# A change to a kernel

A Trainium2 kernel in raw Bass. Each change is traced through the code before it is run; then its result is given, and at the end why.

## The inputs

From the reference program:

~~~python
D_MODEL = 1024
BATCH = 1
SEQ = 1024
DEPTH = 2
CHUNK = 64
N_MIXERS = 3
HEAD_DIM = 64
ROPE_THETA = 10000.0
NORM_EPS = 1e-6
SWA_HEADS = D_MODEL // HEAD_DIM
SWA_KV_HEADS = SWA_HEADS // 8
SWA_GROUP = SWA_HEADS // SWA_KV_HEADS
SWA_WINDOW = 128
SWA_WINDOW_CHUNKS = SWA_WINDOW // CHUNK
SWA_KEYS = SWA_WINDOW_CHUNKS * CHUNK
SWA_Q_WIDTH = SWA_HEADS * HEAD_DIM
SWA_KV_WIDTH = SWA_KV_HEADS * HEAD_DIM
GMLP_BLOCK = 128
GMLP_WIDTH = 2 * D_MODEL
GMLP_GROUPS = 8
GMLP_GROUP_WIDTH = GMLP_WIDTH // GMLP_GROUPS
SB_HEADS = D_MODEL // HEAD_DIM
SB_BLOCK = 128
MLP_HIDDEN = 4 * D_MODEL
N_SWA_LAYERS = (DEPTH + N_MIXERS - 1) // N_MIXERS
N_GMLP_LAYERS = (DEPTH + N_MIXERS - 2) // N_MIXERS
N_SB_LAYERS = (DEPTH + N_MIXERS - 3) // N_MIXERS
MAX_POS_OFFSET = 4096
kernel_name = 'hybrid_chunk_causal_swa_gmlp_stickbreaking_trunk'
~~~

The reference program's inputs, by name, type and shape:

~~~text
x: float32 [1, 1024, 1024]
c: float32 [1, 1024]
positions: int32 [1, 1024]
norm1_gain: float32 [2, 1024]
norm2_gain: float32 [2, 1024]
mod_w: float32 [2, 1024, 6144]
mod_b: float32 [2, 6144]
swa_w_qkv: float32 [1, 1024, 1280]
swa_q_gain: float32 [1, 64]
swa_k_gain: float32 [1, 64]
swa_sinks: float32 [1, 16]
swa_w_o: float32 [1, 1024, 1024]
gmlp_w_uv: float32 [1, 1024, 4096]
gmlp_v_gain: float32 [1, 2048]
gmlp_w_s: float32 [1, 8, 128, 128]
gmlp_s_bias: float32 [1, 8, 128]
gmlp_w_o: float32 [1, 2048, 1024]
sb_w_qkv: float32 [0, 1024, 3072]
sb_w_o: float32 [0, 1024, 1024]
mlp_w1: float32 [2, 1024, 4096]
mlp_w2: float32 [2, 4096, 1024]
~~~

## The kernel

This version passes the check below. Parts that the changes do not touch are left out, as marked.

~~~python
import concourse.bass as bass
from concourse import mybir
from contextlib import ExitStack
D = 1024
S = 1024
P = 128
KC = D // P
HALF = 512
HEADS, KV, HD = 16, 2, 64
GROUP = HEADS // KV
CHUNK = 64
NCH = S // CHUNK
PAD = CHUNK
HIDDEN = 4 * D
MLP_GROUPS = HIDDEN // D
GWIDTH = 2 * D
VCH = GWIDTH // P
EPS = 1e-6
MAGIC = 12582912.0
TWO_PI_1 = 6.28125
TWO_PI_2 = 0.0019350051879882812
TWO_PI_3 = 3.019915981956753e-07
PI = 3.1415925
TWO_PI = 6.283185307179586
LAG = 3
U_Q, U_K, U_V = 0, KC, KC + 1
U_WO = KC + 2
U_MLP = [U_WO + KC, 0]
U_GV = U_MLP[0] + 2 * KC * MLP_GROUPS
U_GU = U_GV + VCH
U_MLP[1] = U_GU + 2 * 2 * KC
UNITS = U_MLP[1] + 2 * KC * MLP_GROUPS
SHIFT1, SCALE1, GATE1, SHIFT2, SCALE2, GATE2 = range(6)
PARTS = 12
def build(nc, x_in, c_in, pos_in, weights, mod_w, cols, mats, ws_in, bias_in, q_dram, v_dram, out):
    f32, f32r, i32 = mybir.dt.float32, mybir.dt.float32r, mybir.dt.int32
    ALU = mybir.AluOpType
    ACT = mybir.ActivationFunctionType
    X = mybir.AxisListType.X
    ctx = ExitStack()
    with ctx:
        def sb(name, shape, dt=f32, where=ctx):
            return where.enter_context(nc.sbuf_tensor(name, shape, dt))
        def sem(name):
            return ctx.enter_context(nc.semaphore(name))
# ... lines 46 to 64 left out
        with ExitStack() as attn:
            kf = sb("kf", [HD, KV, PAD + S], f32, attn)
            vt = sb("vt", [P, PAD + S], f32, attn)
            v_s = sb("v_s", [P, NCH, P], f32, attn)
            with ExitStack() as rope:
                cos = sb("cos", [P, S], f32, rope)
                sin = sb("sin", [P, S], f32, rope)
                qa = sb("qa", [P, 2, S], f32, rope)
                qb = sb("qb", [P, 2, S], f32, rope)
                oa = sb("oa", [P, 2, S], f32, rope)
                ob = sb("ob", [P, 2, S], f32, rope)
            qf = sb("qf", [HD, 2, HALF], f32, attn)
# ... lines 77 to 96 left out
        pp = [ctx.enter_context(nc.psum_tensor(f"pp{i}", [P, S], f32)) for i in range(4)]
        ngain = lambda n: colt[:, KC * n:KC * n + KC]
        mod_b = lambda part: colt[:, 4 * KC + KC * part:4 * KC + KC * part + KC]
        o = 4 * KC + PARTS * KC
        qgain_a, qgain_b, kgain = (colt[:, o + i:o + i + 1] for i in range(3))
# ... lines 102 to 128 left out
        q_rc, q_rb, q_bc, q_cs = sem("q_rc"), sem("q_rb"), sem("q_bc"), sem("q_cs")
        k_normed, k_swap, k_roped, kf_in = sem("k_normed"), sem("k_swap"), sem("k_roped"), sem("kf_in")
        q_roped, q_out = sem("q_roped"), sem("q_out")
        pads = sem("pads")
# ... lines 133 to 148 left out
        X_WO, X_MLP, X_G = 0, [KC, 7 * KC], 5 * KC
        HID_MLP = [2, 2 + KC * MLP_GROUPS + VCH]
        HID_G = 2 + KC * MLP_GROUPS
        RING_MLP, RING_GV = 2 * KC, 2 * KC + KC * MLP_GROUPS
        def static(*v):
            return all(isinstance(i, int) for i in v)
        def split_count(n, half, k):
            return KC + 2 * KC * (n - 1) + KC * half + k + 1
        def squares(n):
            return (KC, 2 * KC, (2 + MLP_GROUPS) * KC, (4 + MLP_GROUPS) * KC)[n]
        def columns_of(half):
            return slice(HALF * half, HALF * half + HALF)
        block = ctx.enter_context(nc.Block())
        @block.sync
        def _(sp):
            sp.dma_start(cond[:, 0, :], c_in).then_inc(c_ld, 16)
            sp.dma_start(colt[:, :], cols).then_inc(const_in, 16)
            sp.dma_start(ones[:, :], mats[:, 1, :]).then_inc(const_in, 16)
            sp.dma_start(ident[:, :], mats[:, 0, :]).then_inc(const_in, 16)
            sp.dma_start(qa[:, 0, :].bitcast(i32), pos_in).then_inc(pos_s, 16)
            for i in range(4):
                sp.dma_start(x[:, 2 * i:2 * i + 2, :], x_in[:, 2 * i:2 * i + 2, :]).then_inc(x_ld[i], 16)
            for q in range(2 * KC):
                sp.dma_start(mod_first[:, q, :], mod_w[q]).then_inc(mf_in[q], 16)
            for s in range(2):
                sp.dma_start(w_raw[:, s, :, :], weights[s]).then_inc(raw_in[s], 16)
            def load_block(pair, s):
                sp.wait_ge(lo_done, pair * 2 + (s - 1))
                sp.dma_start(w_raw[:, s, :, :], weights[pair * 2 + s]).then_inc(raw_in[s], 16)
            def save_q(j):
                sp.wait_ge(q_roped, j + 1)
                for i in range(4):
                    head = 4 * (j % 2) + i
                    for part, src in ((0, oa), (1, ob)):
                        sp.dma_start(q_dram[:, j // 2, 32 * part:32 * part + 32, head, :].rearrange("n d t -> d n t"),
                                     src[32 * i:32 * i + 32, j % 2, :].rearrange("d (n t) -> d n t", t=CHUNK)).then_inc(q_out, 16)
            with sp.Fori(1, 3) as pair:
                for s in range(2):
                    load_block(pair, s)
            for j in range(3):
                save_q(j)
                for s in range(2):
                    load_block(3 + j, s)
            load_block(6, 0)
            save_q(3)
            sp.wait_ge(k_normed, 1)
            sp.dma_start(qb[0:64, 0, :], qa[64:128, 0, :]).then_inc(k_swap, 16)
            sp.dma_start(qb[64:128, 0, :], qa[0:64, 0, :]).then_inc(k_swap, 16)
            sp.wait_ge(k_roped, 2)
            for g in range(KV):
                for part in range(2):
                    sp.dma_start(kf[32 * part:32 * part + 32, g, PAD:],
                                  oa[64 * part + 32 * g:64 * part + 32 * g + 32, 0, :]).then_inc(kf_in, 16)
            load_block(6, 1)
            def load_q(t, n, g):
                if not static(t) or t >= 2:
                    sp.wait_ge(sc_mm, t - 1)
                sp.dma_start(qf[:, g, :], q_dram[n, g]).then_inc(qf_in[g], 16)
            sp.wait_ge(q_out, 16 * 8 * 4)
            for g in range(KV):
                load_q(g, 0, g)
            with sp.Fori(1, NCH) as n:
                for g in range(KV):
                    load_q(n * 2 + g, n, g)
            with sp.Fori(7, UNITS // 2) as pair:
                for s in range(2):
                    load_block(pair, s)
            for n in range(KC):
                sp.wait_ge(evac[n % 2], (UNITS - KC + n) // 2 + 1)
                sp.dma_start(out[n], x[:, n, :]).then_inc(saved, 16)
            sp.wait_ge(saved, 16 * KC)
        @block.gpsimd
        def _(pool):
            def split_lo(pair, s):
                pool.wait_ge(hi_done, pair * 2 + (s + 1))
                nc.gpsimd.tensor_tensor(out=w_lo[:, s, :, :], in0=w_raw[:, s, :, :],
                                        in1=w_hi[:, s, :, :].bitcast(f32), op=ALU.subtract).then_inc(lo_done, 1)
            nc.gpsimd.memset(kf[:, :, 0:PAD], 0.0).then_inc(pads, 1)
            nc.gpsimd.memset(vt[:, 0:PAD], 0.0).then_inc(pads, 1)
            pool.wait_ge(pads, 2)
            with pool.Fori(0, U_WO // 2 + 1) as pair:
                for s in range(2):
                    split_lo(pair, s)
            def normalise(t, g):
                pool.wait_ge(p_sum, t + 1)
                nc.gpsimd.tensor_tensor(out=pr[:, g, :, 0:P], in0=pr[:, g, :, 0:P],
                                        in1=small[:, g, 3, :].unsqueeze(2).to_broadcast([P, 4, P]),
                                        op=ALU.mult).then_inc(p_norm, 1)
            with pool.Fori(0, NCH) as n:
                for g in range(KV):
                    normalise(n * 2 + g, g)
            with pool.Fori(U_WO // 2 + 1, UNITS // 2) as pair:
                for s in range(2):
                    split_lo(pair, s)
        @block.scalar
        def _(act):
            def split_hi(pair, s):
                act.wait_ge(raw_in[s], pair * 16 + 16)
                if not static(pair) or pair:
                    act.wait_ge(gemm, pair * 2 + (s - 1))
                nc.scalar.activation(w_hi[:, s, :, :], w_raw[:, s, :, :], ACT.Copy).then_inc(hi_done, 1)
            def load_mod(q, slot):
                if not static(q) or q >= 2:
                    act.wait_ge(mt_used, q - 1)
                late = 0 if static(q) and q < RING_MLP else 2 * KC
                act.dma_start(mod_t[:, slot, :], mod_w[q + (2 * KC + late)]).then_inc(mt_in[slot], 16)
            def square(k, s):
                nc.scalar.activation(tmp[:, s, :], x[:, bass.ds(k, 1), :].rearrange("p a s -> p (a s)"),
                                     ACT.Square).then_inc(sq_done, 1)
            def deviations(n, half):
                act.wait_ge(ss_mm, 2 * n + half + 1)
                nc.scalar.activation(root[:, 4 * half:4 * half + 4], pp[2][:, HALF * half:HALF * half + 4], ACT.Sqrt,
                                     bias=eps, scale=1.0 / D).then_inc(sd_done, 1)
            def norm(n):
                act.wait_ge(mod_done, 3 * n + 2)
                with act.Fori(0, KC // 2) as i:
                    for s in range(2):
                        act.wait_ge(t_done, i * 2 + (KC * n + s + 1))
                        nc.scalar.activation(h_hi[:, bass.ds(i * 2 + s, 1), :].rearrange("p a s -> p (a s)"), tmp[:, s, :],
                                             ACT.Identity, bias=mod[:, 3 * n, bass.ds(i * 2 + s, 1)]).then_inc(nh_done, 1)
            def closing(pair, n):
                def square_half(s, half):
                    act.wait_ge(*((evac[s], pair + 1) if half else (xa_done, 2 * n - 1 + s)))
                    nc.scalar.activation(tmp[:, s, columns_of(half)], x[:, KC - 2 + s, columns_of(half)],
                                         ACT.Square).then_inc(sq_done if half else sqa_done, 1)
                def high(k, s, half):
                    act.wait_ge(t_done, k + split_count(n, half, 0))
                    nc.scalar.activation(h_hi[:, bass.ds(k, 1), columns_of(half)].rearrange("p a s -> p (a s)"),
                                         tmp[:, s, columns_of(half)], ACT.Identity,
                                         bias=mod[:, 3 * n, bass.ds(k, 1)]).then_inc(nh_done, 1)
                square_half(0, 0)
                square_half(1, 0)
                deviations(n, 0)
                square_half(0, 1)
                act.wait_ge(gemm, pair * 2 + 1)
                split_hi(pair + 1, 0)
                act.wait_ge(mod_done, 3 * n + 2)
                for k in range(4):
                    high(k, k % 2, 0)
                act.wait_ge(gemm, pair * 2 + 2)
                split_hi(pair + 1, 1)
                square_half(1, 1)
                for k in range(4, 6):
                    high(k, k % 2, 0)
                deviations(n, 1)
                for k in range(6, KC):
                    high(k, k % 2, 0)
                with act.Fori(0, KC // 2) as i:
                    for s in range(2):
                        high(i * 2 + s, s, 1)
            act.wait_ge(c_ld, 16)
            nc.scalar.activation(cond[:, 1, :], cond[:, 0, :], ACT.Exp, scale=-1.0).then_inc(cexp, 1)
            for k in range(KC):
                if k % 2 == 0:
                    act.wait_ge(x_ld[k // 2], 16)
                if k >= 2:
                    act.wait_ge(ss_done, k - 1)
                square(k, k % 2)
            act.wait_ge(const_in, 48)
            for half in range(2):
                deviations(0, half)
            split_hi(0, 0)
            split_hi(0, 1)
            norm(0)
            def head_roots(j, heads):
                act.wait_ge(q_ss, j + 1)
                nc.scalar.activation(root[:, 0:heads * KC], pp[2][:, 0:heads * KC], ACT.Sqrt,
                                     bias=eps, scale=1.0 / HD).then_inc(q_sd, 1)
                act.wait_ge(q_rc, j + 1)
                spread = tmp[:, 1, :].rearrange("p (b r h d) -> p b r h d", b=KC, h=heads, d=HD // 2)
                for r in range(4 // heads):
                    ins = nc.scalar.activation(spread[:, :, r, :, :],
                                               inv[:, 0:heads * KC].rearrange("p (b h) -> p b h", h=heads)
                                               .unsqueeze(3).to_broadcast([P, KC, heads, HD // 2]), ACT.Copy)
                ins.then_inc(q_rb, 1)
            load_mod(0, 0)
            load_mod(1, 1)
            for j in range(4):
                slot = j % 2
                act.wait_ge(gemm, 2 * j + 1)
                split_hi(j + 1, 0)
                if j >= 2:
                    act.wait_ge(q_roped, j - 1)
                nc.scalar.activation(qa[:, slot, :], pp[0][:, :], ACT.Copy).then_inc(evac[0], 1)
                if j:
                    load_mod(4 * j, 0)
                load_mod(4 * j + 2, 0) if j == 0 else load_mod(4 * j + 1, 1)
                act.wait_ge(gemm, 2 * j + 2)
                split_hi(j + 1, 1)
                nc.scalar.activation(qb[:, slot, :], pp[1][:, :], ACT.Copy).then_inc(evac[1], 1)
                if j:
                    act.wait_ge(q_roped, j)
                act.wait_ge(evac[0], j + 1)
                nc.scalar.activation(tmp[:, 0, :], qa[:, slot, :], ACT.Square).then_inc(q_sq, 1)
                act.wait_ge(evac[1], j + 1)
                nc.scalar.activation(tmp[:, 1, :], qb[:, slot, :], ACT.Square).then_inc(q_sq, 1)
                load_mod(4 * j + 3, 1) if j == 0 else load_mod(4 * j + 2, 0)
                if j == 0:
                    act.wait_ge(angle, 1)
                    nc.scalar.activation(cos[:, :], cos[:, :], ACT.Sin).then_inc(trig, 1)
                    nc.scalar.activation(sin[:, :], sin[:, :], ACT.Sin).then_inc(trig, 1)
                head_roots(j, 4)
                if j:
                    load_mod(4 * j + 3, 1)
            act.wait_ge(gemm, U_K + 1)
            act.wait_ge(q_roped, 3)
            nc.scalar.activation(qa[:, 0, :], pp[0][:, :], ACT.Copy).then_inc(evac[0], 1)
            act.wait_ge(q_roped, 4)
            act.wait_ge(evac[0], U_K // 2 + 1)
            nc.scalar.activation(tmp[:, 0, :], qa[:, 0, :], ACT.Square).then_inc(q_sq, 1)
            split_hi(5, 0)
            head_roots(4, KV)
            act.wait_ge(gemm, U_V + 1)
            nc.scalar.activation(vt[:, PAD:], pp[1][:, :], ACT.Copy).then_inc(evac[1], 1)
            split_hi(5, 1)
            for j in range(2):
                act.wait_ge(v_tr, j + 1)
                nc.scalar.activation(v_s[:, KC * j:KC * j + KC, :],
                                     pp[1 - j][:, :].rearrange("p (n c) -> p n c", n=KC), ACT.Copy).then_inc(v_cp, 1)
            def probs_copy(t, g):
                act.wait_ge(p_tr, t + 1)
                if not static(t) or t >= 2:
                    act.wait_ge(pv_mm, t - 1)
                nc.scalar.activation(pt[:, g, :], pp[1][:, HALF * g:HALF * g + HALF], ACT.Copy).then_inc(p_cp, 1)
            def out_high(t, n, g):
                act.wait_ge(pv_mm, t + 1)
                rows = slice(64 * g, 64 * g + 64)
                nc.scalar.activation(h_hi[rows, :, bass.ds(n * CHUNK, CHUNK)],
                                     pp[2][rows, HALF * g:HALF * g + HALF].rearrange("p (h t) -> p h t", t=CHUNK),
                                     ACT.Copy).then_inc(o_hi, 1)
            def exps(t, g):
                act.wait_ge(p_sub, t + 1)
                nc.scalar.activation(pr[:, g, :, :], pr[:, g, :, :], ACT.Exp, scale=HD ** -0.5).then_inc(p_exp, 1)
            def window(t, n, e):
                if not static(t) or t >= 4:
                    act.wait_ge(pv_mm, t - 2)
                nc.scalar.activation(v_w[:, e, :], v_s[:, bass.ds(n, 1), :].rearrange("p a c -> p (a c)"),
                                     ACT.Copy).then_inc(vw, 1)
            def step(m, b):
                t = m * 4 + b
                if not static(t) or 2 <= t < 2 * NCH + 2:
                    probs_copy(t - 2, b % 2)
                if not static(t) or 3 <= t:
                    out_high(t - 3, m * 2 + ((b + 1) // 2 - 2), (b + 1) % 2)
                if not static(t) or t < 2 * NCH:
                    exps(t, b % 2)
                    if b % 2 == 0:
                        window(t, m * 2 + b // 2, b // 2)
            act.wait_ge(v_cp, 2)
            for b in range(4):
                step(0, b)
            with act.Fori(1, NCH // 2 - 1) as m:
                for b in range(4):
                    step(m, b)
            for b in range(7):
                step(NCH // 2 - 1 + b // 4, b % 4)
            def residual(pair0, first=0, count=4, split=True):
                with act.Fori(first, first + count) as i:
                    for s in range(2):
                        if split:
                            act.wait_ge(gemm, (i + pair0) * 2 + (s + 1))
                            split_hi(i + (pair0 + 1), s)
                        act.wait_ge(evac[s], i + (pair0 + 1))
                        square(i * 2 + s, s)
            act.wait_ge(o_lo, 2 * NCH)
            for part in range(2):
                act.dma_start(mod_late[:, KC * part:KC * part + KC, :],
                              mod_w[4 * KC + KC * part:4 * KC + KC * part + KC].rearrange("q p s -> p q s")).then_inc(late_in[part], 16)
            residual(U_WO // 2, count=3)
            closing(U_WO // 2 + 3, 1)
            def mlp(layer):
                pair0 = U_MLP[layer] // 2
                c0 = KC * MLP_GROUPS * layer
                def group(g, last=False):
                    with act.Fori(0, 4) as i:
                        for s in range(2):
                            c = g * KC + i * 2 + s
                            pair = g * 8 + i + pair0
                            if layer == 0:
                                act.wait_ge(ss_done, g * KC + 2 * KC)
                                load_mod(c + RING_MLP, s)
                            act.wait_ge(gemm, pair * 2 + (s + 1))
                            act.wait_ge(hid, c + (HID_MLP[layer] - 1))
                            nc.scalar.activation(tmp[:, s, :], pp[s][:, :], ACT.Relu).then_inc(relu, 1)
                            split_hi(pair + 1, s)
                            act.wait_ge(evac[s], pair + 1)
                            nc.scalar.activation(hid_hi[:, bass.ds(i * 2 + s, 1), :].rearrange("p a s -> p (a s)"),
                                                 tmp[:, s, :], ACT.Copy).then_inc(hd_hi, 1)
                    if last:
                        residual(g * 8 + (pair0 + 4), 0, 3)
                        if layer:
                            residual(g * 8 + (pair0 + 4), 3, 1, split=False)
                        else:
                            closing(g * 8 + (pair0 + 7), 2)
                    else:
                        residual(g * 8 + (pair0 + 4))
                with act.Fori(0, MLP_GROUPS - 1) as g:
                    group(g)
                group(MLP_GROUPS - 1, last=True)
            mlp(0)
            def v_unit(i, s):
                c = i * 2 + s
                load_mod(c + RING_GV, s)
                act.wait_ge(gemm, c + (U_GV + 1))
                split_hi(i + (U_GV // 2 + 1), s)
                if not static(c) or c >= 2:
                    act.wait_ge(vtr_mm, c - 1)
                nc.scalar.activation(tmp[:, s, :], pp[s][:, :], ACT.Gelu).then_inc(evac[s], 1)
            def v_copy(c, s, before):
                act.wait_ge(v_stats, c + 1)
                if not static(before) or before:
                    act.wait_ge(v_saved[s], before * 16)
                nc.scalar.activation(v_out[:, s, :], pp[2][:, :], ACT.Copy).then_inc(v_copied, 1)
                act.wait_ge(v_copied, c + 1)
                act.dma_start(v_dram[c], v_out[:, s, :]).then_inc(v_saved[s], 16)
# ... lines 464 to 469 left out
            v_copy(2, 0, 1)
            with act.Fori(2, VCH // 2) as i:
                v_unit(i, 0)
                v_copy(i * 2 - 1, 1, i - 1)
# ... lines 474 to 481 left out
            for kb in range(2):
# ... lines 483 to 487 left out
                act.dma_start(bias[:, :, :], bias_in[groups].rearrange("g p i -> p g i")).then_inc(ws_ld, 16)
                with act.Fori(0, 4) as i:
                    for s in range(2):
                        c = kb * KC + i * 2 + s
# ... lines 492 to 494 left out
                        act.wait_ge(gemm, pair * 2 + (s + 1))
                        split_hi(pair + 1, s)
                        act.wait_ge(hid, c + HID_G)
                        nc.scalar.activation(u_t[:, :], pp[s][:, :], ACT.Gelu).then_inc(evac[s], 1)
# ... lines 499 to 505 left out
        def _(dve):
            chain = [0]
            def own(ins):
                chain[0] += 1
                ins.then_inc(dv, 1)
                dve.wait_ge(dv, chain[0])
            V = nc.vector
            def add_square(idx, s, first=False):
                dve.wait_ge(sq_done, idx + 1)
                dve.wait_ge(ss_done, idx) if not static(idx) or idx else None
                V.tensor_tensor(out=sumsq, in0=sumsq, in1=tmp[:, s, :], op=ALU.add).then_inc(ss_done, 1)
            def scale_add(tile, k, counter):
                V.scalar_tensor_tensor(out=mod_acc[:, :], in0=tile, scalar=cond[:, 2, bass.ds(k, 1)],
                                       in1=mod_acc[:, :], op0=ALU.mult, op1=ALU.add).then_inc(counter, 1)
            def mod_step(q, k, slot, loads):
                dve.wait_ge(mt_in[slot], loads * 16)
                if not static(q) or q:
                    dve.wait_ge(mt_used, q)
                scale_add(mod_t[:, slot, :], k, mt_used)
            def mod_part(part):
                dve.wait_ge(mod_mm, part + 1)
                V.tensor_tensor(out=mod[:, bass.ds(part, 1), :].rearrange("p a k -> p (a k)"),
                                in0=pp[3][:, HALF:HALF + KC], in1=colt[:, bass.ds(part * KC + 4 * KC, KC)],
                                op=ALU.add).then_inc(mod_done, 1)
                V.memset(mod_acc[:, :], 0.0).then_inc(acc_zero, 1)
                dve.wait_ge(acc_zero, part)
            def deviations(n, half):
                dve.wait_ge(sd_done, 2 * n + half + 1)
                own(V.reciprocal(inv[:, 4 * half:4 * half + 4], root[:, 4 * half:4 * half + 4]))
                V.tensor_tensor(out=mod_t[:, 0, columns_of(half)].rearrange("p (b m) -> p b m", m=P),
                                in0=ident[:, :].unsqueeze(1).to_broadcast([P, 4, P]),
                                in1=inv[:, 4 * half:4 * half + 4].unsqueeze(2).to_broadcast([P, 4, P]),
                                op=ALU.mult).then_inc(rb_done, 1)
            def gains(n):
                dve.wait_ge(mod_done, 3 * n + 2)
                own(V.scalar_tensor_tensor(out=amp[:, n, :], in0=mod[:, 3 * n + 1, :], scalar=1.0,
                                           in1=ngain(n), op0=ALU.add, op1=ALU.mult))
            def norm(n):
                gains(n)
                dve.wait_ge(bc_done, 2)
                def scaled(k, s):
                    if not static(k) or k >= 2:
                        dve.wait_ge(h_done, k + (KC * n - 1))
                    V.scalar_tensor_tensor(out=tmp[:, s, :], in0=x[:, bass.ds(k, 1), :].rearrange("p a s -> p (a s)"),
                                           scalar=amp[:, n, bass.ds(k, 1)], in1=pp[2][:, :],
                                           op0=ALU.mult, op1=ALU.mult).then_inc(t_done, 1)
                def low(k, s):
                    dve.wait_ge(nh_done, k + (KC * n + 1))
                    V.scalar_tensor_tensor(out=h_lo[:, bass.ds(k, 1), :].rearrange("p a s -> p (a s)"),
                                           in0=tmp[:, s, :], scalar=mod[:, 3 * n, bass.ds(k, 1)],
                                           in1=h_hi[:, bass.ds(k, 1), :].rearrange("p a s -> p (a s)").bitcast(f32),
                                           op0=ALU.add, op1=ALU.subtract).then_inc(h_done, 1)
                scaled(0, 0)
                scaled(1, 1)
                with dve.Fori(0, KC // 2 - 1) as i:
                    for s in range(2):
                        low(i * 2 + s, s)
                        scaled(i * 2 + (s + 2), s)
                low(KC - 2, 0)
                low(KC - 1, 1)
            def closing(pair, n, gate):
                def residual_half(s, half):
                    dve.wait_ge(*((gemm, pair * 2 + s + 1) if half else (half_mm, 2 * n - 1 + s)))
                    xn = x[:, KC - 2 + s, columns_of(half)]
                    V.scalar_tensor_tensor(out=xn, in0=pp[s][:, columns_of(half)], scalar=mod[:, gate, KC - 2 + s:KC - 1 + s],
                                           in1=xn, op0=ALU.mult, op1=ALU.add).then_inc(evac[s] if half else xa_done, 1)
                def add_half(s, half):
                    before = squares(n) - 2
                    dve.wait_ge(*((sq_done, before + s + 1) if half else (sqa_done, 2 * n - 1 + s)))
                    dve.wait_ge(*((ssa_done, 2 * n - 1) if s and not half else (ss_done, before + s * half)))
                    V.tensor_tensor(out=sumsq[:, columns_of(half)], in0=sumsq[:, columns_of(half)],
                                    in1=tmp[:, s, columns_of(half)], op=ALU.add).then_inc(ss_done if half else ssa_done, 1)
                def scaled(k, s, half):
                    if not static(k) or k >= 2:
                        dve.wait_ge(h_done, k + (split_count(n, half, 0) - 2))
                    V.scalar_tensor_tensor(out=tmp[:, s, columns_of(half)],
                                           in0=x[:, bass.ds(k, 1), columns_of(half)].rearrange("p a s -> p (a s)"),
                                           scalar=amp[:, n, bass.ds(k, 1)], in1=pp[2][:, columns_of(half)],
                                           op0=ALU.mult, op1=ALU.mult).then_inc(t_done, 1)
                def low(k, s, half):
                    dve.wait_ge(nh_done, k + split_count(n, half, 0))
                    h_k = h_hi[:, bass.ds(k, 1), columns_of(half)].rearrange("p a s -> p (a s)")
                    V.scalar_tensor_tensor(out=h_lo[:, bass.ds(k, 1), columns_of(half)].rearrange("p a s -> p (a s)"),
                                           in0=tmp[:, s, columns_of(half)], scalar=mod[:, 3 * n, bass.ds(k, 1)],
                                           in1=h_k.bitcast(f32), op0=ALU.add, op1=ALU.subtract).then_inc(h_done, 1)
                residual_half(0, 0)
                residual_half(1, 0)
                add_half(0, 0)
                add_half(1, 0)
                gains(n)
                deviations(n, 0)
                residual_half(0, 1)
                dve.wait_ge(bc_done, 2 * n + 1)
                scaled(0, 0, 0)
                scaled(1, 1, 0)
                between = {1: (lambda: residual_half(1, 1),), 2: (lambda: add_half(0, 1), lambda: add_half(1, 1)),
                           4: (lambda: deviations(n, 1),)}
                for k in range(KC):
                    low(k, k % 2, 0)
                    if k + 2 < KC:
                        scaled(k + 2, k % 2, 0)
                    for step in between.get(k, ()):
                        step()
                dve.wait_ge(bc_done, 2 * n + 2)
                scaled(0, 0, 1)
                scaled(1, 1, 1)
                with dve.Fori(0, KC // 2 - 1) as i:
                    for s in range(2):
                        low(i * 2 + s, s, 1)
                        scaled(i * 2 + (s + 2), s, 1)
                low(KC - 2, 0, 1)
                low(KC - 1, 1, 1)
            V.memset(vscale[:, 0, :], 0.0).then_inc(hid, 1)
            V.memset(vscale[:, 1, :], 0.0).then_inc(hid, 1)
            own(V.memset(sumsq, 0.0))
            dve.wait_ge(cexp, 1)
            own(V.tensor_scalar(cond[:, 1, :], cond[:, 1, :], 1.0, None, ALU.add))
            own(V.reciprocal(cond[:, 1, :], cond[:, 1, :]))
            own(V.tensor_tensor(out=cond[:, 2, :], in0=cond[:, 0, :], in1=cond[:, 1, :], op=ALU.mult))
            dve.wait_ge(const_in, 48)
            V.tensor_scalar(sink8[:, :], colt[:, sink0:sink0 + 2 * 4], 8.0, None, ALU.mult).then_inc(sink8_done, 1)
            dve.wait_ge(pos_s, 16)
            own(V.tensor_copy(cos[:, :], qa[:, 0, :].bitcast(i32)))
            for k in range(KC):
                add_square(k, k % 2)
            for part in range(2):
                acc = mod_acc[:, :] if part == 0 else tmp[:, 0, :]
                for k in range(KC):
                    q = part * KC + k
                    dve.wait_ge(mf_in[q], 16)
                    if q:
                        dve.wait_ge(mf_used, q)
                    if k == 0:
                        V.tensor_scalar(acc, mod_first[:, q, :], cond[:, 2, 0:1], None, ALU.mult).then_inc(mf_used, 1)
                    else:
                        V.scalar_tensor_tensor(out=acc, in0=mod_first[:, q, :], scalar=cond[:, 2, k:k + 1],
                                               in1=acc, op0=ALU.mult, op1=ALU.add).then_inc(mf_used, 1)
                if part == 0:
                    for half in range(2):
                        deviations(0, half)
            for part in range(2):
                dve.wait_ge(mod_mm, part + 1)
                V.tensor_tensor(out=mod[:, part, :], in0=pp[3][:, HALF * (1 - part):HALF * (1 - part) + KC],
                                in1=mod_b(part), op=ALU.add).then_inc(mod_done, 1)
            norm(0)
            V.memset(mod_acc[:, :], 0.0).then_inc(acc_zero, 1)
# ... lines 652 to 654 left out
            own(V.tensor_scalar(cos[:, :], cos[:, :], MAGIC, None, ALU.subtract))
            for part in (TWO_PI_1, TWO_PI_2, TWO_PI_3):
                own(V.scalar_tensor_tensor(out=sin[:, :], in0=cos[:, :], scalar=-part, in1=sin[:, :],
                                           op0=ALU.mult, op1=ALU.add))
            own(V.tensor_scalar(sin[:, :], sin[:, :], -PI, PI, ALU.max, ALU.min))
# ... lines 660 to 663 left out
            def mods(count):
                for _ in range(count):
                    q = mod_q[0]
                    mod_step(q, q % KC, q % 2, q // 2 + 1)
                    mod_q[0] += 1
            def head_reciprocals(j, heads):
                dve.wait_ge(q_sd, j + 1)
                V.reciprocal(inv[:, 0:heads * KC], root[:, 0:heads * KC]).then_inc(q_rc, 1)
                dve.wait_ge(q_bc, j + 1)
            for j in range(4):
# ... lines 674 to 688 left out
                def turn(dst, src, gain, by):
                    own(V.scalar_tensor_tensor(out=dst[:, slot, :], in0=src[:, slot, :], scalar=gain, in1=tmp[:, by, :],
                                               op0=ALU.mult, op1=ALU.mult))
                turn(oa, qa, qgain_a, 0)
                turn(ob, qb, qgain_b, 1)
                own(V.tensor_tensor(out=oa[:, slot, :], in0=oa[:, slot, :], in1=ob[:, slot, :], op=ALU.subtract))
                turn(qb, qb, qgain_b, 0)
                turn(qa, qa, qgain_a, 1)
                V.tensor_tensor(out=ob[:, slot, :], in0=qb[:, slot, :], in1=qa[:, slot, :], op=ALU.add).then_inc(q_roped, 1)
                mods(1)
            head_reciprocals(4, KV)
            V.scalar_tensor_tensor(out=qa[:, 0, :], in0=qa[:, 0, :], scalar=kgain, in1=pp[2][:, :],
                                   op0=ALU.mult, op1=ALU.mult).then_inc(k_normed, 1)
            dve.wait_ge(k_normed, 1)
            own(V.tensor_tensor(out=tmp[:, 0, :], in0=qa[:, 0, :], in1=cos[:, :], op=ALU.mult))
            dve.wait_ge(q_out, 16 * 8 * 3)
            dve.wait_ge(k_swap, 32)
            own(V.tensor_tensor(out=tmp[:, 1, :], in0=qb[:, 0, :], in1=sin[:, :], op=ALU.mult))
            for r, op in ((slice(0, 64), ALU.subtract), (slice(64, 128), ALU.add)):
                V.tensor_tensor(out=oa[r, 0, :], in0=tmp[r, 0, :], in1=tmp[r, 1, :], op=op).then_inc(k_roped, 1)
            mod_part(3)
            def sums(t, g):
                dve.wait_ge(p_exp, t + 1)
                if not static(t) or t >= 2:
                    dve.wait_ge(p_norm, t - 1)
                V.tensor_reduce(out=small[:, g, 2, :], in_=pr[:, g, :, :], axis=X, op=ALU.add).then_inc(p_tot, 1)
                dve.wait_ge(p_tot, t + 1)
                V.reciprocal(small[:, g, 3, :], small[:, g, 2, :]).then_inc(p_sum, 1)
            def maxima(t, g):
                lo = PAD if static(t) and t < 2 else 0
                sc = pp[0][:, HALF * g:HALF * g + HALF].rearrange("p (r k) -> p r k", k=P)
                dve.wait_ge(sc_mm, t + 1)
# ... lines 721 to 734 left out
            def out_low(t, n, g):
                rows = slice(64 * g, 64 * g + 64)
                cs = bass.ds(n * CHUNK, CHUNK)
                dve.wait_ge(o_hi, t + 1)
                V.tensor_tensor(out=h_lo[rows, :, cs],
                                in0=pp[2][rows, HALF * g:HALF * g + HALF].rearrange("p (h t) -> p h t", t=CHUNK),
                                in1=h_hi[rows, :, cs].bitcast(f32), op=ALU.subtract).then_inc(o_lo, 1)
            def step(m, b):
                t = m * 4 + b
                if not static(t) or 1 <= t < 2 * NCH + 1:
                    sums(t - 1, (b + 1) % 2)
                if not static(t) or t < 2 * NCH:
                    maxima(t, b % 2)
                if not static(t) or 3 <= t:
                    out_low(t - 3, m * 2 + ((b + 1) // 2 - 2), (b + 1) % 2)
# ... lines 750 to 779 left out
            def mlp(layer):
                pair0 = U_MLP[layer] // 2
                c0 = KC * MLP_GROUPS * layer
                def group(g, last=False):
# ... lines 784 to 802 left out
                    if close:
                        closing(g * 8 + (pair0 + 7), 2, GATE2)
                with dve.Fori(0, MLP_GROUPS - 1) as g:
                    group(g)
                group(MLP_GROUPS - 1, last=True)
            mlp(0)
            for half in range(2):
                with dve.Fori(4 * half, 4 * half + 4) as i:
                    for s in range(2):
                        c = i * 2 + s
# ... lines 813 to 829 left out
            for kb in range(2):
                with dve.Fori(0, 4) as i:
                    for s in range(2):
                        c = kb * KC + i * 2 + s
# ... lines 834 to 858 left out
        def _(pe):
            T = nc.tensor
            def ready(pair, s):
                pe.wait_ge(lo_done, pair * 2 + (s + 1))
                if not static(pair) or pair:
                    pe.wait_ge(evac[s], pair)
            def products(s, k, hi, lo, halves=(0, 1)):
                for w, parts in ((w_hi, (hi, lo)), (w_lo, (hi,))):
                    for r in parts:
                        for half in halves:
                            cs = columns_of(half)
                            last = T.matmul(pp[s][:, cs], w[:, s, k, :], r[:, k, cs],
                                            start=(k == 0 and w is w_hi and r is hi),
                                            stop=(k == KC - 1 and w is w_lo))
                return last
            def unit(pair, s, hi, lo, chunk_ready=None, hooks=None):
                ready(pair, s)
                for k in range(KC):
                    if chunk_ready:
                        pe.wait_ge(chunk_ready[0], chunk_ready[1] + k)
                    last = products(s, k, hi, lo)
                    if hooks and k in hooks:
                        hooks[k]()
                last.then_inc(gemm, 1)
            def normed_pair(pair):
                ready(pair, 0)
                for k in range(KC + LAG):
                    if k == LAG:
                        ready(pair, 1)
                    if k < KC:
                        pe.wait_ge(h_done, k + 1)
                        last = products(0, k, h_hi, h_lo)
                        if k == KC - 1:
                            last.then_inc(gemm, 1)
                    if k >= LAG:
                        last = products(1, k - LAG, h_hi, h_lo)
                last.then_inc(gemm, 1)
            def closing_pair(pair, hi, lo, n, columns=None):
                for half in range(2):
                    for s in range(2):
                        if half == 0:
                            ready(pair, s)
                        for k in range(KC):
                            last = products(s, k, hi, lo, (half,))
                            if (half, s, k) == (0, 0, 5) and columns:
                                columns()
                            if (half, s, k) == (1, 0, 4):
                                token_squares(n, 0)
                            if (half, s, k) == (1, 1, 0):
                                spread_norm(n, 0)
                        last.then_inc(gemm if half else half_mm, 1)
            def opening_pair(pair, n):
                ready(pair, 0)
                for half in range(2):
                    for k in range(KC + LAG):
                        if half == 0 and k == LAG:
                            ready(pair, 1)
                        if k < KC:
                            pe.wait_ge(h_done, split_count(n, half, k))
                            last = products(0, k, h_hi, h_lo, (half,))
                            if half and k == KC - 1:
                                last.then_inc(gemm, 1)
                        if k >= LAG:
                            last = products(1, k - LAG, h_hi, h_lo, (half,))
                        if half == 0 and k == LAG + 1:
                            token_squares(n, 1)
                        if half == 0 and k == LAG + 4:
                            spread_norm(n, 1)
                last.then_inc(gemm, 1)
            def mod_columns(part, counter, count, acc=None, place=HALF):
                pe.wait_ge(counter, count)
                acc = mod_acc[:, :] if acc is None else acc
                for k in range(KC):
                    last = T.matmul(pp[3][:, place + k:place + k + 1], acc[:, P * k:P * k + P], ones[:, 0:1],
                                    start=True, stop=True)
                last.then_inc(mod_mm, 1)
            def token_sums(heads, select, counter):
                for b in range(KC):
                    last = T.matmul(pp[2][:, heads * b:heads * b + heads], tmp[:, 0, P * b:P * b + P], select,
                                    start=True, stop=True)
                last.then_inc(counter, 1)
            def spread(counter):
                for b in range(KC):
                    last = T.matmul(pp[2][:, P * b:P * b + P], tmp[:, 1, P * b:P * b + P], ident[:, :],
                                    start=True, stop=True)
                last.then_inc(counter, 1)
            def token_squares(n, half):
                pe.wait_ge(*((ss_done, squares(n)) if half or not n else (ssa_done, 2 * n)))
                for b in range(4):
                    last = T.matmul(pp[2][:, HALF * half + b:HALF * half + b + 1],
                                    sumsq[:, HALF * half + P * b:HALF * half + P * b + P], ones[:, 0:1],
                                    start=True, stop=True)
                last.then_inc(ss_mm, 1)
            def spread_norm(n, half):
                pe.wait_ge(rb_done, 2 * n + half + 1)
                T.matmul(pp[2][:, columns_of(half)], ones[:, :], mod_t[:, 0, columns_of(half)],
                         start=True, stop=True).then_inc(bc_done, 1)
# ... lines 956 to 962 left out
            def head_squares(j):
                if j == 4:
                    pe.wait_ge(q_sq, 9)
                else:
                    pe.wait_ge(q_sum, j + 1)
                if j:
                    pe.wait_ge(q_cs, 2 * j)
                token_sums(*((KV, sel_k) if j == 4 else (4, sel_q)), q_ss)
            def head_spread(j):
                pe.wait_ge(q_rb, j + 1)
                spread(q_bc)
            normed_pair(0)
            for j in range(3):
                unit(1 + j, 0, h_hi, h_lo, hooks={3: lambda: head_squares(j), 6: lambda: head_spread(j)})
                unit(1 + j, 1, h_hi, h_lo)
                if j == 1:
                    mod_columns(2, mt_used, KC)
            unit(4, 0, h_hi, h_lo, hooks={3: lambda: head_squares(3), 6: lambda: head_spread(3)})
            unit(4, 1, h_hi, h_lo, hooks={4: lambda: head_squares(4), 7: lambda: head_spread(4)})
            mod_columns(3, mt_used, 2 * KC)
            pe.wait_ge(evac[1], U_V // 2 + 1)
# ... lines 984 to 989 left out
            def scores(t, n, g):
                pe.wait_ge(qf_in[g], n * 16 + 16)
                if not static(t) or t >= 2:
                    pe.wait_ge(p_sub, t - 1)
                for r in range(4):
                    last = T.matmul(pp[0][:, HALF * g + P * r:HALF * g + P * r + P], qf[:, g, P * r:P * r + P],
                                    kf[:, g, bass.ds(n * CHUNK, P)], start=True, stop=True)
                last.then_inc(sc_mm, 1)
            def turn(t, g):
                pe.wait_ge(p_norm, t + 1)
                if not static(t) or t >= 2:
                    pe.wait_ge(p_cp, t - 1)
                for r in range(4):
                    last = T.transpose(pp[1][:, HALF * g + P * r:HALF * g + P * r + P], pr[:, g, r, 0:P], ident[:, :])
                last.then_inc(p_tr, 1)
            def mix(t, n, g, e):
                pe.wait_ge(p_cp, t + 1)
                pe.wait_ge(vw, n + 1)
                if not static(t) or t >= 2:
                    pe.wait_ge(o_lo, t - 1)
                T.matmul(pp[2][:, HALF * g:HALF * g + HALF], v_w[:, e, :], pt[:, g, :],
                         start=True, stop=True).then_inc(pv_mm, 1)
            def step(m, b):
                t = m * 4 + b
                if not static(t) or t + 1 < 2 * NCH:
                    scores(t + 1, m * 2 + (b + 1) // 2, (b + 1) % 2)
                if not static(t) or 2 <= t < 2 * NCH + 2:
                    mix(t - 2, m * 2 + (b // 2 - 1), b % 2, (b // 2 + 1) % 2)
                if not static(t) or 1 <= t < 2 * NCH + 1:
                    turn(t - 1, (b + 1) % 2)
            pe.wait_ge(kf_in, 16 * 4)
            pe.wait_ge(evac[0], U_WO // 2)
            pe.wait_ge(evac[1], U_WO // 2)
# ... lines 1023 to 1025 left out
            for b in range(4):
                step(0, b)
            with pe.Fori(1, NCH // 2 - 1) as m:
                for b in range(4):
                    step(m, b)
# ... lines 1031 to 1033 left out
            for late in range(2):
                with pe.Fori(U_WO // 2 + 2 * late, U_WO // 2 + 2 * late + 1) as pair:
                    for s in range(2):
                        unit(pair, s, h_hi, h_lo)
                if late == 0:
                    unit(U_WO // 2 + 1, 0, h_hi, h_lo)
                    unit(U_WO // 2 + 1, 1, h_hi, h_lo, hooks={5: lambda: mod_columns(4, mf_used, 3 * KC)})
            closing_pair(U_WO // 2 + 3, h_hi, h_lo, 1, lambda: mod_columns(5, mf_used, 4 * KC))
            def h_units(pair0, first, count=4):
                with pe.Fori(first, count) as i:
                    for s in range(2):
                        unit(i + pair0, s, h_hi, h_lo)
            def hid_units(pair0, hid0, after=None, close=None):
                unit(pair0, 0, hid_hi, hid_lo, (hid, hid0 + 1))
                if after:
                    after()
                unit(pair0, 1, hid_hi, hid_lo)
                with pe.Fori(1, 3 if close else 4) as i:
                    for s in range(2):
                        unit(i + pair0, s, hid_hi, hid_lo)
                if close:
                    closing_pair(pair0 + 3, hid_hi, hid_lo, close)
# ... lines 1056 to 1059 left out
                def down(g, close=None):
                    columns = (lambda: mod_columns(g + 6, mt_used, g * KC + (RING_MLP + KC))) if layer == 0 else None
                    hid_units(g * 8 + (pair0 + 4), g * KC + HID_MLP[layer], columns, close)
# ... lines 1063 to 1070 left out
            def v_turn(c, s, pair):
                pe.wait_ge(evac[s], pair + 1)
                if not static(c) or c:
                    pe.wait_ge(v_copied, c)
                for b in range(KC):
                    last = T.transpose(pp[2][:, P * b:P * b + P], tmp[:, s, P * b:P * b + P], ident[:, :])
                last.then_inc(vtr_mm, 1)
# ... lines 1078 to 1097 left out
            def blend(c, s, kb, i):
                pe.wait_ge(vn, c + 1)
                pe.wait_ge(ws_ld, kb * 48 + 48)
                pe.wait_ge(hid, c + HID_G)
                for b in range(KC):
                    last = T.matmul(pp[2][:, P * b:P * b + P], vf[:, s, b, :],
                                    ws[:, bass.ds(i, 1), :].rearrange("p a t -> p (a t)"), start=True, stop=True)
                last.then_inc(sp_mm, 1)
# ... lines 1106 to 1112 left out
def kernel(x, c, positions, norm1_gain, norm2_gain, mod_w, mod_b, swa_w_qkv, swa_q_gain, swa_k_gain,
# ... lines 1114 to 1118 left out
    def blocks(w):
        k, n = w.shape
        return w.reshape(k // D, KC, P, n // P, P).transpose(0, 3, 2, 1, 4)
    def columns(v):
        return v.reshape(-1, P).T
# ... lines 1124 to 1132 left out
    def mlp_blocks(layer):
        up, down = blocks(f["w1"][layer])[0], blocks(f["w2"][layer])
        for g in range(MLP_GROUPS):
            order.extend((up[KC * g:KC * g + KC], down[g]))
# ... lines 1137 to 1142 left out
    half = np.concatenate([f["qg"][0][:HD // 2]] * 4), np.concatenate([f["qg"][0][HD // 2:]] * 4)
# ... lines 1144 to 1146 left out
    cols = np.concatenate(
        [columns(g) for g in (f["n1"][0], f["n2"][0], f["n1"][1], f["n2"][1])]
        + [columns(f["mb"].reshape(-1))]
        + [a[:, None] for a in (half[0], half[1], kgain, np.tile(freq, 4), np.full(P, EPS, np.float32))]
# ... lines 1151 to 1166 left out
    dram = {k: nc.dram_tensor(k, a.shape, mybir.dt.from_np(a.dtype), kind="ExternalInput").ap() for k, a in arrays.items()}
    q_dram = nc.dram_tensor("q_dram", (NCH, KV, HD, GROUP, CHUNK), mybir.dt.float32, kind="Internal").ap()
    v_dram = nc.dram_tensor("v_dram", (VCH, P, S), mybir.dt.float32, kind="Internal").ap()
    out = nc.dram_tensor("out", (KC, P, S), mybir.dt.float32, kind="ExternalOutput").ap()
# ... lines 1171 to 1174 left out
~~~

## The check

Each version is built for the chip and then run in the instruction-level simulator with its race detector on. The run must end, and the outputs must be finite and agree with the reference within bounds. A version can fail by a data race, a semaphore race, a deadlock, NaN or inf, wrong values, a read of memory that it has not written, or a refusal by the build. The simulator fills memory that was never written with NaN and refuses most reads of bytes that still belong to an earlier tile.

## Change 1, to the kernel above

~~~diff
--- before.py
+++ after.py
@@ -191,20 +191,13 @@
                     load_block(3 + j, s)
             load_block(6, 0)
             save_q(3)
-            sp.wait_ge(k_normed, 1)
-            sp.dma_start(qb[0:64, 0, :], qa[64:128, 0, :]).then_inc(k_swap, 16)
-            sp.dma_start(qb[64:128, 0, :], qa[0:64, 0, :]).then_inc(k_swap, 16)
-            sp.wait_ge(k_roped, 2)
-            for g in range(KV):
-                for part in range(2):
-                    sp.dma_start(kf[32 * part:32 * part + 32, g, PAD:],
-                                  oa[64 * part + 32 * g:64 * part + 32 * g + 32, 0, :]).then_inc(kf_in, 16)
             load_block(6, 1)
             def load_q(t, n, g):
                 if not static(t) or t >= 2:
                     sp.wait_ge(sc_mm, t - 1)
                 sp.dma_start(qf[:, g, :], q_dram[n, g]).then_inc(qf_in[g], 16)
             sp.wait_ge(q_out, 16 * 8 * 4)
+            sp.wait_ge(k_roped, 2)
             for g in range(KV):
                 load_q(g, 0, g)
             with sp.Fori(1, NCH) as n:
@@ -293,9 +286,8 @@
                 deviations(n, 1)
                 for k in range(6, KC):
                     high(k, k % 2, 0)
-                with act.Fori(0, KC // 2) as i:
-                    for s in range(2):
-                        high(i * 2 + s, s, 1)
+                for k in range(KC):
+                    high(k, k % 2, 1)
             act.wait_ge(c_ld, 16)
             nc.scalar.activation(cond[:, 1, :], cond[:, 0, :], ACT.Exp, scale=-1.0).then_inc(cexp, 1)
             for k in range(KC):
@@ -356,15 +348,23 @@
             act.wait_ge(q_roped, 4)
             act.wait_ge(evac[0], U_K // 2 + 1)
             nc.scalar.activation(tmp[:, 0, :], qa[:, 0, :], ACT.Square).then_inc(q_sq, 1)
+            head_roots(4, KV)
             split_hi(5, 0)
-            head_roots(4, KV)
             act.wait_ge(gemm, U_V + 1)
             nc.scalar.activation(vt[:, PAD:], pp[1][:, :], ACT.Copy).then_inc(evac[1], 1)
+            act.wait_ge(k_normed, 1)
+            act.dma_start(qb[0:64, 0, :], qa[64:128, 0, :]).then_inc(k_swap, 16)
+            act.dma_start(qb[64:128, 0, :], qa[0:64, 0, :]).then_inc(k_swap, 16)
             split_hi(5, 1)
             for j in range(2):
                 act.wait_ge(v_tr, j + 1)
                 nc.scalar.activation(v_s[:, KC * j:KC * j + KC, :],
                                      pp[1 - j][:, :].rearrange("p (n c) -> p n c", n=KC), ACT.Copy).then_inc(v_cp, 1)
+            act.wait_ge(k_roped, 2)
+            for g in range(KV):
+                for part in range(2):
+                    act.dma_start(kf[32 * part:32 * part + 32, g, PAD:],
+                                  oa[64 * part + 32 * g:64 * part + 32 * g + 32, 0, :]).then_inc(kf_in, 16)
             def probs_copy(t, g):
                 act.wait_ge(p_tr, t + 1)
                 if not static(t) or t >= 2:
@@ -428,9 +428,9 @@
                                 act.wait_ge(ss_done, g * KC + 2 * KC)
                                 load_mod(c + RING_MLP, s)
                             act.wait_ge(gemm, pair * 2 + (s + 1))
+                            split_hi(pair + 1, s)
                             act.wait_ge(hid, c + (HID_MLP[layer] - 1))
                             nc.scalar.activation(tmp[:, s, :], pp[s][:, :], ACT.Relu).then_inc(relu, 1)
-                            split_hi(pair + 1, s)
                             act.wait_ge(evac[s], pair + 1)
                             nc.scalar.activation(hid_hi[:, bass.ds(i * 2 + s, 1), :].rearrange("p a s -> p (a s)"),
                                                  tmp[:, s, :], ACT.Copy).then_inc(hd_hi, 1)
@@ -599,7 +599,7 @@
                 scaled(0, 0, 0)
                 scaled(1, 1, 0)
                 between = {1: (lambda: residual_half(1, 1),), 2: (lambda: add_half(0, 1), lambda: add_half(1, 1)),
-                           4: (lambda: deviations(n, 1),)}
+                           3: (lambda: deviations(n, 1),)}
                 for k in range(KC):
                     low(k, k % 2, 0)
                     if k + 2 < KC:
@@ -609,12 +609,10 @@
                 dve.wait_ge(bc_done, 2 * n + 2)
                 scaled(0, 0, 1)
                 scaled(1, 1, 1)
-                with dve.Fori(0, KC // 2 - 1) as i:
-                    for s in range(2):
-                        low(i * 2 + s, s, 1)
-                        scaled(i * 2 + (s + 2), s, 1)
-                low(KC - 2, 0, 1)
-                low(KC - 1, 1, 1)
+                for k in range(KC):
+                    low(k, k % 2, 1)
+                    if k + 2 < KC:
+                        scaled(k + 2, k % 2, 1)
             V.memset(vscale[:, 0, :], 0.0).then_inc(hid, 1)
             V.memset(vscale[:, 1, :], 0.0).then_inc(hid, 1)
             own(V.memset(sumsq, 0.0))
@@ -922,7 +920,7 @@
                             last = products(1, k - LAG, h_hi, h_lo, (half,))
                         if half == 0 and k == LAG + 1:
                             token_squares(n, 1)
-                        if half == 0 and k == LAG + 4:
+                        if half == 0 and k == LAG + 3:
                             spread_norm(n, 1)
                 last.then_inc(gemm, 1)
             def mod_columns(part, counter, count, acc=None, place=HALF):
~~~

### Trace

1. The diff in order.
   - SP loses the `k_swap` DMAs (qa to qb), the `kf_in` DMAs (oa to kf) and the `k_normed` wait. `k_roped` is now waited before the first `load_q` (qf).
   - ACT `closing`: the second-half `high` loop is unrolled (tmp, h_hi, `nh_done`).
   - ACT K/V part: `head_roots(4, KV)` goes before `split_hi(5, 0)`. The swap DMAs come after the V copy, the kf DMAs after the `v_cp` copies.
   - ACT `mlp`: `split_hi(pair + 1, s)` goes ahead of the `hid` wait and the Relu (w_hi, `hi_done`).
   - DVE `closing`: `deviations(n, 1)` moves from `between[4]` to `between[3]` (inv, mod_t, `sd_done`, `rb_done`).
   - DVE `closing`: the second-half loop is unrolled.
   - PE `opening_pair`: `spread_norm(n, 1)` moves from k == 7 to k == 6 (pp[2], `rb_done`, `bc_done`).

2. Swap DMAs on ACT. Could they read qa too early, or overwrite qb while it is still read? `act.wait_ge(k_normed, 1)` follows the DVE write of qa[:, 0]. The last readers of qb slot 0 are the j = 2 rotations, ended by `q_roped` = 3, and ACT has already waited for `q_roped` 4. Both orders are present.

3. kf DMAs. They read oa slot 0 after `act.wait_ge(k_roped, 2)`. DVE writes oa only after `q_out` 384 and `k_swap` 32. The `q_out` wait is unchanged, and save_q(3), the only other source of `q_out`, reads slot 1. The old SP program also had save_q(3) free to be in flight there. The reader, PE, keeps `pe.wait_ge(kf_in, 16 * 4)`, and its `scores` precede the score consumers through `sc_mm`. No printed access to kf is newly unordered.

4. qf takes 2*512*4 = 4096 bytes, allocated after the rope stack closes, so it lies where cos [P, S] (4096 bytes) was. Does SP still wait for the last cos read? That read is the `own` multiply before `k_roped`, and `sp.wait_ge(k_roped, 2)` stands before `load_q(0, 0, 0)`. This closes it.

5. Can the K/V reorder lock up? `head_roots(4)` needs `q_ss` 5 from `unit(4, 1)` hook 4. That unit needs `lo_done` 10 and `evac[1]` 4, both supplied through ACT's j = 3 work. Hook 7 needs `q_rb` 5, which `head_roots(4)` gives; `q_rc` 5 comes from DVE `head_reciprocals(4)`, whose inputs are `q_sd` 5 and earlier loads. `split_hi(5, 0)` then needs `gemm` 9 and block 10. The block load waits for `lo_done` 9, so it does not depend on the delayed split. `load_block(6, 0)` waits for `lo_done` 11 and save_q(3) comes later, but DVE needs only 384 of `q_out`. `k_normed` precedes ACT's swap, and `k_swap` precedes `k_roped`. No cycle appears. The V transposes at 984 to 989 are left out.

6. `mlp` hoist. `split_hi(pair + 1, s)` waits for `gemm` at pair*2 + s + 1, exactly the preceding wait, so PE has finished with w_hi slot s. Pool's read of that slot ended before PE's `lo_done` wait for the unit. The load of the next block needs `lo_done` of the current one, already met. The Relu merely runs later; `evac[s]` is still waited after it. The DVE part of `group` is left out, but the hoisted wait does not hang on `hid`.

7. Unrolled loops. `low(0)`, `scaled(2)`, up to `low(5)`, `scaled(7)`, `low(6)`, `low(7)` is the old sequence. Slots k % 2 match and the `static` guards keep k >= 2 waits. The ACT loop has the same eight calls. No change of meaning.

8. Now `closing` with n = 1. `split_count(1, 0, k)` is 8 + 0 + 0 + k + 1 = k + 9. `norm(0)` leaves `h_done` at 8. Each first-half `low(k)` adds one: 9 after low(0), 12 after low(3), 13 after low(4).

   DVE order by k:
   - k = 0: low(0), scaled(2)
   - k = 1: low(1), scaled(3), residual_half(1, 1)
   - k = 2: low(2), scaled(4), add_half(0, 1), add_half(1, 1)
   - k = 3: low(3), scaled(5), then the moved `deviations(1, 1)`
   - k = 4: low(4), scaled(6)

9. Does ACT reach its own `deviations(1, 1)` by then? It runs high 0 to 3, the split, `square_half(1, 1)` (needs `evac[1]`, from DVE k = 1), then high(4) and high(5). high(5) needs `t_done` 5 + 9 = 14, which is scaled(5), issued at DVE k = 3 before the moved call. ACT therefore arrives at `act.wait_ge(ss_mm, 2 * n + half + 1)`, that is `ss_mm` >= 4.

10. Who raises `ss_mm` to 4? The two halves of n = 0 give 2, and `token_squares(1, 0)` in `closing_pair` gives 3. The fourth is `token_squares(n, 1)`, printed only in `opening_pair`, under `half == 0 and k == LAG + 1`, so k = 4. In that same iteration, earlier in program order, stands `pe.wait_ge(h_done, split_count(n, half, k))`: for k = 4 this is `h_done` >= 13. The value 13 requires DVE's low(4).

11. DVE at k = 3 sits in `dve.wait_ge(sd_done, 2 * n + half + 1)`, `sd_done` >= 4. It is raised only by ACT after `ss_mm` 4, which PE gives only after `h_done` 13, which DVE gives only by low(4) after that wait. `h_done` stays at 12. Could another increment supply it? In printed code only the two `low` functions raise `h_done`, and the n = 1 thresholds match exactly 8 earlier counts, as `scaled(2)` waiting for 9 confirms. The cycle DVE to ACT to PE to DVE is closed. Before the edit the call followed low(4), so PE had its 13.

12. `spread_norm(n, 1)` at k == 6 would need `rb_done`, after PE has waited for `h_done` 15 from low(6). With deviations ahead of low(6), that alone would be harmless; it is never reached.

13. Weighing: the moves in the K path, the hoist and the unrolls close. The early `deviations(n, 1)` stops every schedule at the first closing, with PE held at `h_done` 13 against 12. The forecast is a deadlock.

Verdict before the run: it deadlocks (chance of passing: 3 in 100).

### Result

The version deadlocked.

~~~text
DeadlockException: Deadlock detected!
simulate(): machine quiescent with 64 timeline(s) still parked — deadlock:
  core 0 I-2649: parked on SemWait { wait: SyncWait { sync_type: semaphore, id: 147, ant_name: Some("sd_done"), wait_mode: sem_ge_imm, wait_value: Some(4), wait_reg: None }, receive_overhead_ns: 7 }
  core 0 I-274: parked on SemWait { wait: SyncWait { sync_type: semaphore, id: 102, ant_name: Some("hi_done"), wait_mode: sem_ge_reg, wait_value: None, wait_reg: Some("Pool_tmp_271") }, receive_overhead_ns: 35 }
[cut]
~~~

## Trying a fix

Steps 8 to 11 found it: I-2649 parked on `sd_done` 4 is DVE's moved `deviations(1, 1)`; Pool's `hi_done` wait is likely downstream; the list is cut. Repair: `token_squares(n, 1)` at k == LAG, needing only `h_done` 12 from low(3). This keeps the early deviations for all three closings.

~~~diff
--- before.py
+++ after.py
@@ -919,5 +919,5 @@
                         if k >= LAG:
                             last = products(1, k - LAG, h_hi, h_lo, (half,))
-                        if half == 0 and k == LAG + 1:
+                        if half == 0 and k == LAG:
                             token_squares(n, 1)
                         if half == 0 and k == LAG + 3:
~~~

At k == 3 PE has waited for `h_done` 12, which low(3) gives before DVE's `sd_done` wait. `ss_done` 16 comes from `add_half(1, 1)` at DVE k = 2, so `ss_mm` 4 and `sd_done` 4 follow. The write goes to the second half of pp[2], while `scaled` reads the first. `spread_norm` at k == 6 still follows it. The remaining risk is a hidden fault in the K path or the `mlp` hoist, whose DVE part is left out. Chance of passing: 85 in 100.

The patched version passed the check.

The run confirms that the deadlock is gone and that no second fault lay behind it; the patched version was not run on a chip. The patch cures the fault: PE's column sums come one trip earlier, and no wait is added; the `ss_done` wait inside `token_squares` now stands before the products of k == 4. It gives up no part of the change. Moving `deviations(n, 1)` back to entry 4 of `between` is the other place to mend, at the cost of that hunk. No run tested the remaining hunks alone.

## Why change 1 failed

A wait must not depend, through other engines, on work placed behind it on its own in-order engine. The printed `closing` and `opening_pair` decide the case. Before the change, entry 4 of `between` ran after `low(4)`, so DVE's wait for the roots no longer stood in front of the count that PE needs to reach its column sums. A chip would hang too (not run): the Trainium skill's page "Debugging Trainium Hangs" names unsatisfiable semaphore waits as a cause of hangs.

The trace in hindsight. Steps 8 to 11 decided it, and they hold. In step 10, the two `ss_mm` counts for n = 0 rest on PE lines left out, and so do the calls of `opening_pair`; that DVE is parked on `sd_done` 4 agrees with both, and so does the pass after the patch inside `opening_pair`. Step 5 said that the V transposes are left out. The pass of the patched version, which differs from the failing one only in the `token_squares` line, settles in the simulator the doubts about the moved K DMAs, the hoisted split and the unrolled loops, together with the early `spread_norm` of step 12.

To carry over. When a step that waits on another engine is moved earlier between a producer's increments, count that producer's semaphore at the new place, and compare it with every wait that the other engines must pass before they can answer.
